# A change to a kernel

A Trainium2 kernel in raw Bass. Each change is traced through the code before it is run; then its result is given, and at the end why.

## The inputs

From the reference program:

~~~python
D_MODEL = 1024
BATCH = 1
SEQ = 256
DEPTH = 1
N_MEM = 256
ML_HEADS = 4
ML_DQK = 128
ML_DV = 256
ML_CHUNK = 64
ML_CONV = 4
FX_HEADS = 8
FX_DH = 128
FX_BLOCK = 128
CA_HEADS = 4
CA_DH = 256
N_EXPERTS = 32
TOP_K = 4
D_FF = D_MODEL
SWIGLU_LIMIT = 7.0
SWIGLU_ALPHA = 1.702
EPS = 1e-5
N_BRANCH = 3
ML_QK_W = ML_HEADS * ML_DQK
ML_V_W = ML_HEADS * ML_DV
FX_W = FX_HEADS * FX_DH
CA_W = CA_HEADS * CA_DH
BRANCH_W = 1024
SPLITS = (ML_QK_W, ML_QK_W, ML_V_W, ML_HEADS, ML_HEADS, ML_V_W,
          FX_W, FX_W, FX_W, FX_HEADS, CA_W, N_BRANCH * D_MODEL)
D_IN_PROJ = 2 * ML_QK_W + 2 * ML_V_W + 2 * ML_HEADS + 3 * FX_W + FX_HEADS + CA_W + N_BRANCH * D_MODEL
kernel_name = "hybrid_mlstm_fox_memxattn_moe"
_drawn_inputs = setup_inputs
def setup_inputs(seed: int = 0) -> dict:
    key = jax.random.key(seed)
    ks = jax.random.split(key, 24)
    f32 = jnp.float32
    nrm = lambda k, shape, s: jax.random.normal(k, shape, f32) * s
    Ld = DEPTH
    return {
        "x": nrm(ks[0], (BATCH, SEQ, D_MODEL), 1.0),
        "mem": nrm(ks[1], (BATCH, N_MEM, D_MODEL), 1.0),
        "norm_mix": 1.0 + nrm(ks[2], (Ld, D_MODEL), 0.1),
        "w_in": nrm(ks[3], (Ld, D_MODEL, D_IN_PROJ), D_MODEL ** -0.5),
        "b_ml_gates": jnp.concatenate([nrm(ks[4], (Ld, ML_HEADS), 0.1),
                                       3.0 + nrm(ks[5], (Ld, ML_HEADS), 0.5)], axis=-1),
        "conv_ml": nrm(ks[6], (Ld, ML_CONV, 2 * ML_QK_W), ML_CONV ** -0.5),
        "ml_head_norm": 1.0 + nrm(ks[7], (Ld, ML_V_W), 0.1),
        "b_fx_gate": 1.0 + nrm(ks[8], (Ld, FX_HEADS), 0.5),
        "norm_mem": 1.0 + nrm(ks[9], (Ld, D_MODEL), 0.1),
        "w_mem_kv": nrm(ks[10], (Ld, D_MODEL, 2 * CA_W), D_MODEL ** -0.5),
        "w_branch": nrm(ks[11], (Ld, N_BRANCH, BRANCH_W, D_MODEL), BRANCH_W ** -0.5),
        "w_out": nrm(ks[12], (Ld, D_MODEL, D_MODEL), D_MODEL ** -0.5),
        "norm_moe": 1.0 + nrm(ks[13], (Ld, D_MODEL), 0.1),
        "w_router": nrm(ks[14], (Ld, D_MODEL, N_EXPERTS), D_MODEL ** -0.5),
        "b_router": nrm(ks[15], (Ld, N_EXPERTS), 0.01),
        "w_exp_in": nrm(ks[16], (Ld, N_EXPERTS, D_MODEL, 2 * D_FF), D_MODEL ** -0.5),
        "b_exp_in": nrm(ks[17], (Ld, N_EXPERTS, 2 * D_FF), 0.01),
        "w_exp_out": nrm(ks[18], (Ld, N_EXPERTS, D_FF, D_MODEL), D_FF ** -0.5),
        "b_exp_out": nrm(ks[19], (Ld, N_EXPERTS, D_MODEL), 0.01),
        "norm_final": 1.0 + nrm(ks[20], (D_MODEL,), 0.1),
    }
def setup_inputs(seed=0):
    import zlib
    import numpy as np
    out = dict(_drawn_inputs(seed))
    spreads = {}
    factors = {'b_exp_in': 8.0, 'b_exp_out': 8.0}
    for name, (base, spread) in spreads.items():
        noise = np.random.default_rng([zlib.crc32(name.encode()), seed]).standard_normal(out[name].shape)
        drawn = base * np.exp(spread * noise) if base else spread * noise
        out[name] = __import__('jax').numpy.asarray(drawn.astype(out[name].dtype))
    for name, factor in factors.items():
        out[name] = (out[name] * factor).astype(out[name].dtype)
    return out
~~~

## The kernel

This version passes the check below. Parts that the changes do not touch are left out, as marked.

~~~python
import concourse.bass as bass
from concourse import mybir
from contextlib import ExitStack
F32 = mybir.dt.float32
F32R = mybir.dt.float32r
I32 = mybir.dt.int32
U32 = mybir.dt.uint32
ALU = mybir.AluOpType
ACT = mybir.ActivationFunctionType
AX = mybir.AxisListType
P = 128
D = 1024
KT = D // P
S = 256
TT = S // P
ML_H, ML_DV = 4, 256
FX_H, CA_H = 8, 4
NE, TOPK, FF = 32, 4, 1024
EPS = 1e-5
LIMIT, ALPHA = 7.0, 1.702
FX_SCALE = float(128) ** -0.5
# ... lines 22 to 26 left out
W1, W2 = 2 * FF // UW, D // UW
# ... lines 28 to 36 left out
UNITS = [(name, kind, j) for name, kind in SEGMENTS for j in range(2)]
SLOTS = [(name, kind, j, half) for name, kind, j in UNITS for half in range(2)]
ON_DVE = {"b0", "b1", "b2", "out"}
# ... lines 40 to 85 left out
def act_drains(i):
    return sum(SLOTS[n][0] not in ON_DVE for n in range(i + 1))
def dve_drains(i):
    return sum(SLOTS[n][0] in ON_DVE for n in range(i + 1))
def build(nc, x, mem, norm_mix, w_in, b_ml_gates, conv_ml, ml_head_norm, b_fx_gate, norm_mem,
# ... lines 91 to 93 left out
    with ctx:
        def sb(name, shape, dt=F32):
            return ctx.enter_context(nc.sbuf_tensor(name, shape, dt))
        def sem(name):
            return ctx.enter_context(nc.semaphore(name))
        bank = [ctx.enter_context(nc.psum_tensor(f"bank{b}", [P, 512], F32)) for b in range(8)]
        xs = sb("xs", [P, TT, D])
# ... lines 101 to 103 left out
        fxv = sb("fxv", [P, TT, D])
# ... lines 105 to 108 left out
        gfin = sb("gfin", [P, D])
        ident = sb("ident", [P, P])
        before = sb("before", [P, P])
# ... lines 112 to 124 left out
        br = sb("br", [P, NE])
        ss = sb("ss", [P, 2, 4])
        sq = sb("sq", [P, 2])
        std = sb("std", [P, 2, 4])
        rstd = sb("rstd", [P, 2, 4])
        cF = sb("cF", [12, S])
        mrun = sb("mrun", [4, S])
        acol = sb("acol", [P, TT, 4])
        floor = sb("floor", [P, TT, 4])
        p_a = sb("p_a", [P, 512])
        p_b = sb("p_b", [P, 512])
        p_t = sb("p_t", [P, 512])
        negmax = sb("negmax", [P, 2])
        esum = sb("esum", [P, 2])
        rsum = sb("rsum", [P, 2])
        den = sb("den", [P, TT, 4])
        rden = sb("rden", [P, TT, 4])
        fac = sb("fac", [P, TT, 4])
        msq = sb("msq", [P, TT, 4])
        tT = fxqT
        tn = fxv
        b2rows = fxkT[:, :, :].rearrange("p c s -> p (c s)")[0:NE, 0:D]
        square_dump = [fxkT[:, 4 * t:4 * t + 4, :].rearrange("p c s -> p (c s)") for t in range(TT)]
        moe_a = fxqT[:, :, :].rearrange("p c s -> p (c s)")
        moe_b = fxkT[:, :, :].rearrange("p c s -> p (c s)")
        got = moe_a[:, 0:512]
        gotT = moe_a[:, 512:1024].rearrange("p (q h c) -> p q h c", q=4, h=2)
# ... lines 152 to 157 stand in the diff
        selW = sb("selW", [P, TT, 2, CAP])
        logits = sb("logits", [P, TT, NE])
        top = sb("top", [P, TT, 8])
        topi = sb("topi", [P, TT, 8], U32)
        topf = sb("topf", [P, TT, 8])
        topw = sb("topw", [P, TT, TOPK])
        hot = p_b[:, 0:256].rearrange("p (t j e) -> p t j e", t=TT, j=TOPK)
        mask = sb("mask", [P, TT, NE])
        comb = sb("comb", [P, TT, NE + 2])
        rank = sb("rank", [P, TT, NE + 2])
        combT = p_b[0:NE, 256:512]
        most = sb("most", [P, 1], I32)
        mixing = ExitStack()
        def part(name, shape, dt=F32):
            return mixing.enter_context(nc.sbuf_tensor(name, shape, dt))
        ring = [part(f"ring{b}", [P, KT, UW]) for b in range(RING)]
        big_b = part("big_b", [P, 2 * D])
        caqT = big_b[:, :].rearrange("p (c s) -> p c s", c=KT)
        fpre, fabs, fexp, fln, lf, grow, arow_, mrow_ = (big_b[0:12, S * n:S * (n + 1)] for n in range(8))
        ipre = grow[0:4, :]
        arow = arow_[0:4, :]
        mrow = mrow_[0:4, :]
        big_e = part("big_e", [P, TT * ML_H * (ML_DV + 1)])
        mval = big_e[:, :].rearrange("p (t h v) -> p t h v", t=TT, h=ML_H)
        vm = big_e[:, 0:2 * D].rearrange("p (t d) -> p t d", t=TT)
        pick = part("pick", [12, 12, P])
        fxmask = part("fxmask", [P, 384])
        big_a = part("big_a", [P, 2 * (D + 4)])
        xn = big_a[:, 0:2 * D].rearrange("p (t d) -> p t d", t=TT)
        num = big_a[:, :].rearrange("p (t h v) -> p t h v", t=TT, h=ML_H)
        gsig = big_a[:, 0:2 * D].rearrange("p (c s) -> p c s", c=KT)
        big_f = part("big_f", [P, 2 * D])
# ... lines 190 to 213 left out
        router_in, b1_in, b2_in, final_in, out_sent = (sem(n) for n in ("router_in", "b1_in", "b2_in", "final_in", "out_sent"))
        consts = sem("consts")
        pool_step = sem("pool_step")
        proj_done = sem("proj_done")
        act_drained, dve_drained = sem("act_drained"), sem("dve_drained")
        filled = {b: sem(f"bank{b}_filled") for b in range(4, 8)}
        drained = {b: sem(f"bank{b}_drained") for b in range(4, 8)}
        squares = sem("squares")
        std_ready = sem("std_ready")
        scaled = sem("scaled")
        ml_ready = sem("ml_ready")
        pre_zero = sem("pre_zero")
        conv_sum, conv_sig, qk_ready = sem("conv_sum"), sem("conv_sig"), sem("qk_ready")
        gate_lin, gate_log, gates_ready = sem("gate_lin"), sem("gate_log"), sem("gates_ready")
        act_step = sem("act_step")
        col_ready = sem("col_ready")
        ml_arg, ml_exp, ml_masked = sem("ml_arg"), sem("ml_exp"), sem("ml_masked")
        ml_num, ml_ms, ml_std, ml_y = sem("ml_num"), sem("ml_ms"), sem("ml_std"), sem("ml_y")
        max_ready, exp_ready, prob_ready, pt_ready, y_ready = (sem(n) for n in ("max_ready", "exp_ready", "prob_ready", "pt_ready", "y_ready"))
        dve_step = sem("dve_step")
        tT_ready, logits_done, topm_ready, topw_exp = (sem(n) for n in ("tT_ready", "logits_done", "topm_ready", "topw_exp"))
        mask_ready, rank_done, route_ready, comb_turned, combT_ready = (sem(n) for n in ("mask_ready", "rank_done", "route_ready", "comb_turned", "combT_ready"))
        bias_done = sem("bias_done")
        sel_ready, selW_ready, gather_done, got_ready = (sem(n) for n in ("sel_ready", "selW_ready", "gather_done", "got_ready"))
        got_turned, gotT_ready, pick_ready, act_turned, act_ready = (sem(n) for n in ("got_turned", "gotT_ready", "pick_ready", "act_turned", "act_ready"))
        sq_ready, rstd_ready = sem("sq_ready"), sem("rstd_ready")
        b1_zero, round_end = sem("b1_zero"), sem("round_end")
# ... lines 241 to 247 stand in the diff
                    "caq": C_CQ, "g0": C_G, "g1": C_G + D, "g2": C_G + 2 * D}
            if name in base:
                m, c = w_in[0], base[name]
            elif name in ("mk", "mv"):
                m, c = w_mem_kv[0], D * (name == "mv")
            elif name == "out":
                m, c = w_out[0], 0
            else:
                m, c = w_branch[0, int(name[1])], 0
            return m[:, c + UW * j:c + UW * (j + 1)].rearrange("(k p) n -> p k n", p=P)
        def for_rounds(eng, body):
            eng.wait_ge(route_ready, 1)
            busiest = eng.value_load(most[0:1, 0:1], min_val=0, max_val=S)
            body(0, first=True)
            with eng.If(busiest > CAP):
                with eng.Fori(1, ROUNDS) as r:
                    with eng.If(busiest > r * CAP):
                        body(r)
        @block.sync
        def _(sp):
            for t in range(TT):
                sp.dma_start(xs[:, t, :], x[0, P * t:P * (t + 1), :]).then_inc(x_in[t], 16)
            sp.dma_start(rows[16:24, :], norm_moe[0].rearrange("(r n) -> r n", n=P)).then_inc(rows_in, 16)
            sp.dma_start(rows[24:32, :], ml_head_norm[0].rearrange("(r n) -> r n", n=P)).then_inc(rows_in, 16)
            sp.dma_start(rows[32:64, :], conv_ml[0].rearrange("j (r n) -> (j r) n", n=P)).then_inc(rows_in, 16)
            for u, (name, kind, j) in enumerate(UNITS):
                b = u % RING
                if u >= RING:
                    sp.wait_ge(weights_split, 2 * (u - RING) + 2)
                if u == 0:
                    src = unit_source(name, j)
                    sp.dma_start(ring[b][:, :, 0:HW], src[:, :, 0:HW]).then_inc(first_half_in, 16)
                    sp.dma_start(ring[b][:, :, HW:UW], src[:, :, HW:UW]).then_inc(weights_in[b], 16)
                else:
                    sp.dma_start(ring[b][:, :, :], unit_source(name, j)).then_inc(weights_in[b], 16)
                if u == 0:
                    wv = w_in[0].rearrange("(k p) n -> p k n", p=P)
                    sp.dma_start(wg[:, :, 0:4], wv[:, :, C_F:C_F + 4]).then_inc(gatew_in, 16)
                    sp.dma_start(wg[:, :, 4:12], wv[:, :, C_FF:C_FF + 8]).then_inc(gatew_in, 16)
                    sp.dma_start(wg[:, :, 12:16], wv[:, :, C_I:C_I + 4]).then_inc(gatew_in, 16)
                    sp.dma_start(bI[:, :], b_ml_gates[0, 0:4].rearrange("(a n) -> a n", n=1)).then_inc(gateb_in, 16)
                    sp.dma_start(bF[0:4, :], b_ml_gates[0, 4:8].rearrange("(a n) -> a n", n=1)).then_inc(gateb_in, 16)
                    sp.dma_start(bF[4:12, :], b_fx_gate[0].rearrange("(a n) -> a n", n=1)).then_inc(gateb_in, 16)
                if u == 1:
                    sp.dma_start(mems[:, :, :], mem[0].rearrange("(t p) d -> p t d", p=P)).then_inc(mem_in, 16)
            def load_w1(e, p, j):
                w = w_exp_in[0, e:e + 1] if isinstance(e, int) else w_exp_in[0, bass.ds(e, 1)]
                part_, low = j // 2, D // 2 * (j % 2)
                src = w[:, low:low + D // 2, FF * part_:FF * (part_ + 1)].rearrange("e (k p) n -> p (e k) n", p=P)
                sp.dma_start(w1_buf[p][j][:, :, :], src).then_inc(w1_in[p][j], 16)
            def load_w2(e, j):
                w = w_exp_out[0, e:e + 1] if isinstance(e, int) else w_exp_out[0, bass.ds(e, 1)]
                src = w[:, FF // 2 * j:FF // 2 * (j + 1), :].rearrange("e (k p) n -> p (e k) n", p=P)
                sp.dma_start(w2_buf[j][:, :, :], src).then_inc(w2_in[j], 16)
            def load_w1_after(pair, e, p):
                for j in range(W1):
                    sp.wait_ge(w1_used[p][j], pair)
                    load_w1(e, p, j)
            def load_w2_after(n, e):
                for j in range(W2):
                    sp.wait_ge(w2_used[j], n)
# ... lines 309 to 311 left out
                    load_w1_after(pair, e + p, p)
                    load_w2_after(pair * 2 + p, e + p)
            sp.wait_ge(proj_done, FIRST["caq"] + 11)
            for j in range(RING, W1):
                load_w1(0, 0, j)
            sp.wait_ge(dve_drained, dve_drains(FIRST["b2"] + 3))
            sp.wait_ge(proj_done, FIRST["b2"] + 4)
            for j in range(W2):
                load_w2(0, j)
            for u in range(len(UNITS) - RING, len(UNITS)):
                sp.wait_ge(weights_split, 2 * u + 2)
                load_w1(0, 0, u % RING)
            sp.wait_ge(proj_done, len(SLOTS))
            for j in range(W1):
                load_w1(1, 1, j)
            with sp.Fori(0, AHEAD) as m:
                for p in range(2):
                    load_w1_after(m + 1, m * 2 + 2 + p, p)
                    load_w2_after(m * 2 + 1 + p, m * 2 + 1 + p)
            load_w2_after(2 * AHEAD + 1, 2 * AHEAD + 1)
            with sp.Fori(AHEAD + 1, NE // 2) as m:
                load_pair(m, m * 2)
            sp.wait_ge(route_ready, 1)
            busiest = sp.value_load(most[0:1, 0:1], min_val=0, max_val=S)
            with sp.If(busiest > CAP):
                with sp.Fori(1, ROUNDS) as r:
                    with sp.If(busiest > r * CAP):
# ... lines 339 to 345 stand in the diff
        def _(pool):
            pool.memset(eps[:, :], EPS).then_inc(consts, 1)
            pool.memset(ident[:, :], 0.0).then_inc(pool_step, 1)
            pool.memset(before[:, :], 1.0).then_inc(pool_step, 1)
            pool.memset(fxmask[:, :], 0.0).then_inc(pool_step, 1)
            pool.memset(pick[:, :, :], 0.0).then_inc(pool_step, 1)
            pool.memset(ones[:, :], 1.0).then_inc(consts, 1)
            pool.memset(mval[:, :, :, ML_DV:ML_DV + 1], 1.0).then_inc(consts, 1)
            pool.wait_ge(pool_step, 4)
            pool.affine_select(out=ident[:, :], in_=ident[:, :], compare_op=ALU.not_equal, fill=1.0,
                               base=0, pattern=[[-1, P]], channel_multiplier=1).then_inc(consts, 1)
            pool.affine_select(out=before[:, :], in_=before[:, :], compare_op=ALU.is_gt, fill=0.0,
                               base=0, pattern=[[1, P]], channel_multiplier=-1).then_inc(consts, 1)
            pool.affine_select(out=pick[:, :, :], in_=pick[:, :, :], compare_op=ALU.not_equal, fill=-1.0,
                               base=0, pattern=[[-1, 12], [0, P]], channel_multiplier=1).then_inc(consts, 1)
            for c in (0, 256):
                pool.affine_select(out=fxmask[:, c:c + P], in_=fxmask[:, c:c + P], compare_op=ALU.is_ge,
                                   fill=-1e30, base=0, pattern=[[-1, P]], channel_multiplier=1).then_inc(consts, 1)
            pool.iota(slots_f[:, :], [[1, CAP * (ROUNDS + 1)]], base=0, channel_multiplier=0,
                      allow_small_or_imprecise_dtypes=True).then_inc(consts, 1)
            for h in range(ML_H):
                pool.wait_ge(ml_exp, h + 1)
                for n, c in enumerate((0, 256)):
                    pool.affine_select(out=p_b[:, c:c + P], in_=p_b[:, c:c + P], compare_op=ALU.is_ge,
                                       fill=0.0, base=0, pattern=[[1, P]],
                                       channel_multiplier=-1).then_inc(ml_masked, 1)
            pool.wait_ge(qk_ready, 4)
# ... lines 373 to 375 left out
        def _(act):
# ... lines 377 to 382 left out
            def square_sums(src, n, loaded):
# ... lines 384 to 387 left out
                act.activation(std[:, :, 0:1], ss[:, :, 0:1], ACT.Sqrt, bias=eps[:, 0:1],
                               scale=1.0 / D).then_inc(std_ready, 1)
            def round_turned(hi, user, g):
                for q in range(4):
                    act.wait_ge(filled[4 + q], turn(4 + q, (user, q)))
                    for c in range(2):
                        ins = act.activation(hi[:, 2 * q + c, :], bank[4 + q][:, S * c:S * (c + 1)], ACT.Copy,
                                             scale=g[:, 2 * q + c:2 * q + c + 1])
                    ins.then_inc(turned_rounded, 1)
            def round_weights(i):
                if i >= len(SLOTS):
# ... lines 399 to 406 left out
                act.activation(w_hi[i % 2][:, :, :], ring[u % RING][:, :, HW * (i % 2):HW * (i % 2 + 1)],
                               ACT.Copy).then_inc(weights_rounded, 1)
            act.wait_ge(consts, 1)
            warm(ACT.Sqrt)
            square_sums(xs, 0, x_in)
# ... lines 412 to 417 left out
            def drain(i):
                name, kind, j, half = SLOTS[i]
                if name in ON_DVE:
                    return
                act.wait_ge(proj_done, i + 1)
                src = pair = bank[i % 4][:, :].rearrange("p (c s) -> p c s", c=2)
                c0, col = 4 * j + 2 * half, UW * j + HW * half
                fun, scale = ACT.Copy, 1.0
                if name == "mlqk":
                    dst, src = pre[:, c0:c0 + 2, 3:S + 3], pair
                elif name == "mlv":
                    dst = mval[:, :, 2 * j + half, 0:ML_DV]
                elif name == "mlo":
                    dst, fun = sig_o[:, :, col:col + HW], ACT.Sigmoid
                elif name == "fxq":
                    dst, src, scale = fxqT[:, c0:c0 + 2, :], pair, FX_SCALE
                elif name == "fxk":
                    dst, src = fxkT[:, c0:c0 + 2, :], pair
                elif name == "fxv":
                    dst = fxv[:, :, col:col + HW]
                elif name == "mk":
                    dst, src = kmT[:, c0:c0 + 2, :], pair
                elif name == "mv":
                    dst = vm[:, :, col:col + HW]
                elif name == "caq":
                    dst, src = caqT[:, c0:c0 + 2, :], pair
                else:
                    if name in ("g1", "g2"):
                        act.wait_ge(dve_drained, 4 * int(name[1]))
                    dst, src, fun = gsig[:, c0:c0 + 2, :], pair, ACT.Sigmoid
                act.activation(dst, src, fun, scale=scale).then_inc(act_drained, 1)
# ... lines 449 to 451 left out
            def gate_logs():
# ... lines 453 to 455 left out
                act.activation(fexp, fabs, ACT.Exp, scale=-1.0).then_inc(act_step, 1)
                act.wait_ge(act_step, 2)
                act.activation(fln, fexp, ACT.Ln, bias=1.0).then_inc(gate_log, 1)
            def gate_columns():
                act.wait_ge(filled[5], turn(5, ("gcol", 0)))
                col = bank[5][:, 0:16].rearrange("p (w t h) -> p w t h", w=2, t=TT)
                act.activation(acol[:, :, :], col[:, 0], ACT.Copy)
                act.activation(floor[:, :, :], col[:, 1], ACT.Exp, scale=-1.0).then_inc(drained[5], 1)
# ... lines 464 to 469 left out
            def ml_values(h):
                for t in range(TT):
# ... lines 472 to 474 left out
                    act.activation(num[:, t, h, :], bank[6 + t][:, 0:ML_DV + 1],
                                   ACT.Copy).then_inc(drained[6 + t], 1)
            p_scr = [fxv[:, t, ML_DV * h:ML_DV * (h + 1)] for t in range(TT) for h in range(ML_H)]
            def ml_norm():
                act.wait_ge(ml_ms, 1)
                act.activation(std[:, :, :], msq[:, :, :], ACT.Sqrt, bias=eps[:, 0:1],
                               scale=1.0 / ML_DV).then_inc(ml_std, 1)
# ... lines 482 to 489 left out
            def fx_turn(h):
# ... lines 491 to 493 left out
                act.activation(p_t[:, 0:384], bank[5][:, 0:384], ACT.Copy).then_inc(drained[5], 1)
            def fx_values(h):
                act.wait_ge(filled[6], turn(6, ("fx_o", h)))
                act.activation(yfxT[:, h, :], bank[6][:, 0:S], ACT.Copy).then_inc(drained[6], 1)
            def ca_scores(h):
# ... lines 499 to 501 left out
                for t in range(TT):
                    ins = act.activation(p_b[:, S * t:S * (t + 1)], bank[4][:, S * t:S * (t + 1)], ACT.Exp,
                                         bias=negmax[:, t:t + 1], scale=CA_SCALE, accum_out=esum[:, t:t + 1])
                    ins.then_inc(drained[4] if t else exp_ready, 1)
            def ca_turn(h):
# ... lines 507 to 509 left out
                act.activation(p_t[:, :], bank[5][:, :], ACT.Copy).then_inc(drained[5], 1)
            def ca_values(h):
                act.wait_ge(filled[6], turn(6, ("ca_o", h)))
                act.activation(ycaT[:, 2 * h:2 * h + 2, :], bank[6][:, :].rearrange("p (c s) -> p c s", c=2),
                               ACT.Copy).then_inc(drained[6], 1)
# ... lines 515 to 519 left out
            def split_fx():
                act.wait_ge(proj_done, FIRST["b0"] + 4)
                act.activation(o_hi[:, :, :], yfxT[:, :, :], ACT.Copy).then_inc(o_rounded, 1)
            def split_ca():
                act.wait_ge(proj_done, FIRST["b1"] + 4)
                act.activation(o_hi[:, :, :], ycaT[:, :, :], ACT.Copy).then_inc(o_rounded, 1)
            def square_out(q):
                act.wait_ge(dve_drained, dve_drains(FIRST["out"] + q))
                for t in range(TT):
                    act.activation(sq_dump[:, t, q, :], xs[:, t, HW * q:HW * (q + 1)], ACT.Square,
# ... lines 530 to 536 left out
            for i in range(len(SLOTS)):
                if i != LAST_B2:
                    round_weights(i + 2)
                drain(i)
                if SLOTS[i][0] == "b2":
                    act.wait_ge(dve_drained, dve_drains(i))
                    c0 = 2 * (i - FIRST["b2"])
                    act.activation(h_hi[:, c0:c0 + 2, :], merged[:, c0:c0 + 2, :], ACT.Copy).then_inc(o_rounded, 1)
# ... lines 545 to 555 left out
                if i == 44:
                    act.wait_ge(proj_done, 45)
                    act.dma_start(gfin[:, :], norm_final.partition_broadcast(P)).then_inc(final_in, 16)
# ... lines 559 to 563 left out
            act.activation(std[:, :, 0:1].rearrange("p t o -> p (t o)"), sq[:, :], ACT.Sqrt, bias=eps[:, 0:1],
                           scale=1.0 / D).then_inc(std_ready, 1)
# ... lines 566 to 570 left out
            act.activation(tn[:, 1, :], xs[:, 1, :], ACT.Copy, scale=rstd[:, 1, 0:1]).then_inc(scaled_act, 1)
            def keep_gathered(k):
                act.wait_ge(gather_done, k)
                act.activation(got, bank[2][:, :], ACT.Copy).then_inc(got_ready, 1)
            def expert(r, n):
                act.wait_ge(gate_ready, n + 1)
                act.activation(sig, gate, ACT.Sigmoid, scale=ALPHA).then_inc(sig_ready, 1)
                keep_gathered(n + r + 2)
                act.wait_ge(selT_done, n + 1)
                act.activation(selWT, bank[6][:, 0:S].rearrange("p (t n) -> p t n", t=TT),
                               ACT.Copy).then_inc(selWT_ready, 1)
                act.wait_ge(act_turned, n + 1)
                act.activation(aT, bank[4][:, :].rearrange("p (q h c) -> p q h c", q=4, h=2),
                               ACT.Copy).then_inc(aT_ready, 1)
                act.wait_ge(w2_used[1], n + 1)
                act.activation(yS, bank[5][:, :], ACT.Copy).then_inc(yS_ready, 1)
            def experts(r, first=False):
                keep_gathered(r * (NE + 1) + 1)
                if first:
                    act.wait_ge(comb_turned, 1)
                    act.activation(combT, bank[7][0:NE, 0:S], ACT.Copy).then_inc(combT_ready, 1)
                with act.Fori(0, NE // 2) as m:
                    for p in range(2):
                        expert(r, r * NE + m * 2 + p)
                act.wait_ge(got_ready, (r + 1) * (NE + 1))
                act.sem_inc(round_end, 1)
            for_rounds(act, experts)
            warm(ACT.Sqrt)
            act.wait_ge(moe_end, 1)
            for t in range(TT):
# ... lines 601 to 606 stand in the diff
            def step(ins):
                steps[0] += 1
                ins.then_inc(dve_step, 1)
                dve.wait_ge(dve_step, steps[0])
            def scale_rows(src, dst, n):
                dve.wait_ge(std_ready, n + 1)
                step(dve.reciprocal(rstd[:, :, 0:1], std[:, :, 0:1]))
                for t in range(TT):
                    dve.tensor_scalar(dst[:, t, :], src[:, t, :], rstd[:, t, 0:1], None, ALU.mult).then_inc(scaled, 1)
            def split_turned(hi, lo, user, g, done):
                for q in range(4):
                    dve.wait_ge(turned_rounded, 4 * done + q + 1)
                    for c in range(2):
                        ins = dve.scalar_tensor_tensor(
                            out=lo[:, 2 * q + c, :], in0=bank[4 + q][:, S * c:S * (c + 1)],
                            scalar=g[:, 2 * q + c:2 * q + c + 1], in1=hi[:, 2 * q + c, :].bitcast(F32),
                            op0=ALU.mult, op1=ALU.subtract)
                    ins.then_inc(drained[4 + q], 1)
            def split_weights(i):
                if i >= len(SLOTS):
                    return
                dve.wait_ge(weights_rounded, i + 1)
                dve.tensor_tensor(w_lo[i % 2][:, :, :], ring[i // 2 % RING][:, :, HW * (i % 2):HW * (i % 2 + 1)],
                                  w_hi[i % 2][:, :, :].bitcast(F32), ALU.subtract).then_inc(weights_split, 1)
            dve.memset(pre[:, :, 0:3], 0.0).then_inc(pre_zero, 1)
            scale_rows(xs, xn, 0)
            dve.wait_ge(filled[7], turn(7, ("rows", 0)))
# ... lines 634 to 638 left out
            def drain(i):
                name, kind, j, half = SLOTS[i]
                if name not in ON_DVE:
                    return
                dve.wait_ge(proj_done, i + 1)
                if name == "out":
                    cut = xs[:, :, UW * j + HW * half:UW * j + HW * (half + 1)]
                    dve.tensor_tensor(cut, bank[i % 4][:, :].rearrange("p (t c) -> p t c", t=TT), cut,
                                      ALU.add).then_inc(dve_drained, 1)
                    return
                c0 = 4 * j + 2 * half
                pair = bank[i % 4][:, :].rearrange("p (c s) -> p c s", c=2)
                if c0 == 0:
                    dve.wait_ge(act_drained, act_drains(i))
                if name == "b0":
                    dve.tensor_tensor(merged[:, c0:c0 + 2, :], pair, gsig[:, c0:c0 + 2, :], ALU.mult).then_inc(dve_drained, 1)
                    return
                step(dve.tensor_tensor(gsig[:, c0:c0 + 2, :], pair, gsig[:, c0:c0 + 2, :], ALU.mult))
                dve.tensor_tensor(merged[:, c0:c0 + 2, :], merged[:, c0:c0 + 2, :], gsig[:, c0:c0 + 2, :],
                                  ALU.add).then_inc(dve_drained, 1)
            def conv(i):
# ... lines 660 to 664 left out
                for tap in range(4):
                    for c in range(2):
# ... lines 667 to 669 left out
                        if tap == 0:
                            ins = dve.tensor_scalar(a, src, w, None, ALU.mult)
                        else:
                            ins = dve.scalar_tensor_tensor(out=a, in0=src, scalar=w, in1=a, op0=ALU.mult, op1=ALU.add)
                        ins.then_inc(conv_sum, 1)
                    dve.wait_ge(conv_sum, 8 * i + 2 * tap + 2)
            def conv_silu(i):
                dve.wait_ge(conv_sig, i + 1)
                dve.tensor_tensor(qkT[:, 2 * i:2 * i + 2, :], p_a[:, :].rearrange("p (c s) -> p c s", c=2),
                                  p_b[:, :].rearrange("p (c s) -> p c s", c=2), ALU.mult).then_inc(qk_ready, 1)
# ... lines 680 to 682 left out
            def gates():
                dve.wait_ge(gateb_in, 48)
                dve.wait_ge(filled[4], turn(4, ("gates", 0)))
                step(dve.tensor_scalar(ipre, bank[4][0:4, S:2 * S], bI[:, 0:1], None, ALU.add))
                dve.tensor_scalar(fpre, bank[4][0:12, 0:S], bF[:, 0:1], None, ALU.add).then_inc(gate_lin, 1)
            def gate_sums():
                dve.wait_ge(gate_lin, 1)
                dve.wait_ge(gate_log, 1)
                step(dve.scalar_tensor_tensor(out=lf, in0=fpre, scalar=0.0, in1=fln,
                                              op0=ALU.min, op1=ALU.subtract))
                dve.wait_ge(consts, ALL_CONSTS)
                step(dve.memset(fabs, 1.0))
                step(dve.tensor_tensor_scan(cF[:, :], fabs, lf, 0.0, ALU.mult, ALU.add))
                step(dve.tensor_tensor(arow[:, :], ipre, cF[0:4, :], ALU.subtract))
                step(dve.tensor_tensor_scan(mrun[:, :], arow[:, :], arow[:, :], 0.0, ALU.max, ALU.max))
# ... lines 698 to 700 left out
            def ml_scores(h):
# ... lines 702 to 712 left out
                dve.scalar_tensor_tensor(out=p_t[:, 0:384], in0=bank[4][:, 0:384], scalar=ML_SCALE,
                                         in1=p_b[:, 0:384], op0=ALU.mult, op1=ALU.mult).then_inc(drained[4], 1)
            def ml_norm():
# ... lines 716 to 718 left out
                step(dve.tensor_scalar(den[:, :, :], num[:, :, :, ML_DV:ML_DV + 1].rearrange("p t h o -> p t (h o)"),
                                       -1.0, None, ALU.mult))
                step(dve.tensor_tensor(den[:, :, :], num[:, :, :, ML_DV:ML_DV + 1].rearrange("p t h o -> p t (h o)"),
                                       den[:, :, :], ALU.max))
                step(dve.tensor_tensor(den[:, :, :], den[:, :, :], floor[:, :, :], ALU.max))
                step(dve.reciprocal(rden[:, :, :], den[:, :, :]))
                step(dve.tensor_tensor(msq[:, :, :], ss[:, :, :], rden[:, :, :], ALU.mult))
                dve.tensor_tensor(msq[:, :, :], msq[:, :, :], rden[:, :, :], ALU.mult).then_inc(ml_ms, 1)
                dve.wait_ge(ml_std, 1)
                step(dve.reciprocal(fac[:, :, :], std[:, :, :]))
                step(dve.tensor_tensor(fac[:, :, :], fac[:, :, :], rden[:, :, :], ALU.mult))
                dve.wait_ge(act_drained, act_drains(FIRST["mlo"] + 3))
                for t in range(TT):
                    for h in range(ML_H):
                        v = num[:, t, h, 0:ML_DV]
                        dve.scalar_tensor_tensor(out=v, in0=v, scalar=fac[:, t, h:h + 1],
                                                 in1=sig_o[:, t, ML_DV * h:ML_DV * (h + 1)],
                                                 op0=ALU.mult, op1=ALU.mult).then_inc(ml_y, 1)
# ... lines 737 to 744 left out
            def turn_out(q):
                b = OUT_BANKS[q]
                dve.wait_ge(filled[b], turn(b, ("moe", q)))
                for c in range(2):
                    ins = dve.tensor_scalar(tT[:, 2 * q + c, :], bank[b][:, S * c:S * (c + 1)],
                                            g_moe[:, 2 * q + c:2 * q + c + 1], None, ALU.mult)
                ins.then_inc(drained[b], 1)
            def normalise(cuts):
                step(dve.reciprocal(rsum[:, :], esum[:, :]))
                for t, (a, b) in enumerate(cuts):
                    dve.tensor_scalar(p_b[:, a:b], p_b[:, a:b], rsum[:, t:t + 1], None, ALU.mult).then_inc(prob_ready, 1)
            def fx_scores(h):
                dve.wait_ge(filled[4], turn(4, ("fx_s", h)))
                dve.tensor_tensor(p_a[:, 0:384], bank[4][:, 0:384], fxmask[:, :], ALU.add).then_inc(drained[4], 1)
                dve.wait_ge(drained[4], turn(4, ("fx_s", h)))
                step(dve.tensor_reduce(negmax[:, 0:1], p_a[:, 0:128], AX.X, ALU.max, negate=True))
                dve.tensor_reduce(negmax[:, 1:2], p_a[:, 128:384], AX.X, ALU.max, negate=True).then_inc(max_ready, 1)
                dve.wait_ge(exp_ready, 2 * h + 2)
                normalise(((0, 128), (128, 384)))
            def ca_scores(h):
                dve.wait_ge(filled[4], turn(4, ("ca_s", h)))
                step(dve.tensor_reduce(negmax[:, :], bank[4][:, :].rearrange("p (t m) -> p t m", t=TT), AX.X, ALU.max))
                dve.tensor_scalar(negmax[:, :], negmax[:, :], -CA_SCALE, None, ALU.mult).then_inc(max_ready, 1)
                dve.wait_ge(exp_ready, 2 * FX_H + h + 1)
                dve.wait_ge(drained[4], turn(4, ("ca_s", h)))
                normalise(((0, 256), (256, 512)))
            work = dict(conv=conv, conv_silu=conv_silu, gate_tokens=gate_tokens, gates=gates, gate_sums=gate_sums, mem_turn=mem_turn,
                        ml_scores=ml_scores, ml_norm=ml_norm,
# ... lines 773 to 781 stand in the diff
                    dve.tensor_tensor(h_lo[:, c0:c0 + 2, :], merged[:, c0:c0 + 2, :],
                                      h_hi[:, c0:c0 + 2, :].bitcast(F32), ALU.subtract).then_inc(o_split, 1)
                if i == LAST_B2:
                    split_weights(i + 2)
                for name, *arg in STAGES.get(i, []):
                    if name in work:
                        work[name](*arg)
                if i == 1:
                    scale_rows(mems, xn, 1)
            turn_out(3)
            dve.wait_ge(squares, 2 * 2 + 2 * 4)
            dve.tensor_reduce(sq[:, :], ss[:, :, :], AX.X, ALU.add).then_inc(sq_ready, 1)
            dve.wait_ge(std_ready, 3)
            dve.reciprocal(rstd[:, :, 0:1], std[:, :, 0:1]).then_inc(rstd_ready, 1)
            dve.wait_ge(rstd_ready, 1)
            dve.wait_ge(router_in, 32)
            for t in range(TT):
                dve.wait_ge(logits_done, t + 1)
                step(dve.scalar_tensor_tensor(out=logits[:, t, :], in0=bank[t][:, 0:NE], scalar=rstd[:, t, 0:1],
                                              in1=br[:, :], op0=ALU.mult, op1=ALU.add))
                step(dve.max(top[:, t, :], logits[:, t, :]))
                step(dve.max_index(topi[:, t, :], top[:, t, :], logits[:, t, :]))
            step(dve.tensor_copy(topf[:, :, :], topi[:, :, :]))
            dve.tensor_scalar(negmax[:, :], top[:, :, 0:1].rearrange("p t o -> p (t o)"), -1.0, None,
                              ALU.mult).then_inc(topm_ready, 1)
            step(dve.tensor_tensor(hot[:, 0], slots_f[:, 0:NE].unsqueeze(1).to_broadcast([P, TOPK, NE]),
                                   topf[:, 0, 0:TOPK].unsqueeze(2).to_broadcast([P, TOPK, NE]), ALU.is_equal))
            step(dve.tensor_tensor(hot[:, 1], slots_f[:, 0:NE].unsqueeze(1).to_broadcast([P, TOPK, NE]),
# ... lines 810 to 812 left out
            dve.tensor_scalar(tn[:, 0, :], xs[:, 0, :], rstd[:, 0, 0:1], None, ALU.mult).then_inc(scaled, 1)
            dve.memset(comb[:, :, NE:NE + 2], 0.0)
            step(dve.memset(rank[:, :, NE:NE + 2], -1.0))
            dve.wait_ge(topw_exp, 2)
            step(dve.reciprocal(rsum[:, :], esum[:, :]))
            dve.wait_ge(mask_ready, 1)
            for t in range(TT):
                step(dve.tensor_scalar(topw[:, t, :], topw[:, t, :], rsum[:, t:t + 1], None, ALU.mult))
                step(dve.tensor_tensor(hot[:, t], hot[:, t], topw[:, t, :].unsqueeze(2).to_broadcast([P, TOPK, NE]),
                                       ALU.mult))
            step(dve.tensor_reduce(comb[:, :, 0:NE], hot[:, :, :, :].rearrange("p t j e -> p t e j"), AX.X, ALU.add))
            dve.wait_ge(rank_done, 1)
            counts = bank[3][:, 128:192].rearrange("p (t e) -> p t e", t=TT)
            step(dve.scalar_tensor_tensor(out=rank[:, :, 0:NE], in0=counts, scalar=1.0, in1=mask[:, :, :],
                                          op0=ALU.add, op1=ALU.mult))
            step(dve.tensor_scalar(rank[:, :, 0:NE], rank[:, :, 0:NE], 1.0, None, ALU.subtract))
            dve.tensor_reduce(most[:, :], bank[3][:, 192:224], AX.X, ALU.max).then_inc(route_ready, 1)
            def add_biases():
                for q in range(4):
# ... lines 832 to 834 left out
                    dve.tensor_tensor(xs[:, t, cut], bank[4 + q][:, :], xs[:, t, cut], ALU.add).then_inc(put_added, 1)
                dve.wait_ge(put_added, 4)
# ... lines 837 to 841 left out
            def select_weighted(r, e):
                for t in range(TT):
                    twice = slots_f[:, bass.ds(r * CAP, CAP)].unsqueeze(1).to_broadcast([P, 2, CAP])
                    ins = dve.tensor_scalar(selW[:, t, :, :], twice, rank[:, t, bass.ds(e, 1)],
                                            comb[:, t, bass.ds(e, 1)], ALU.is_equal, ALU.mult)
# ... lines 847 to 849 left out
            def take_turned(k):
                dve.wait_ge(got_turned, k)
                weights = g_moe.rearrange("p (h q) -> p q h", h=2)
                for h in range(2):
                    dve.tensor_tensor(gotT[:, :, h, :],
                                      bank[3][:, :].rearrange("p (q h c) -> p q h c", q=4, h=2)[:, :, h, :],
                                      weights[:, :, h].unsqueeze(2).to_broadcast([P, 4, CAP]),
                                      ALU.mult).then_inc(gotT_ready, 1)
            def expert(r, m, mg, p):
# ... lines 859 to 865 left out
                dve.scalar_tensor_tensor(out=lin, in0=lin, scalar=1.0, in1=gate, op0=ALU.add,
                                         op1=ALU.mult).then_inc(ffn_step, 1)
                dve.wait_ge(ffn_step, n * 2 + 2)
                dve.wait_ge(sig_ready, n + 1)
                dve.tensor_tensor(act_out, lin, sig, ALU.mult).then_inc(act_ready, 1)
                pick_expert(e + 1)
                dve.wait_ge(gather_done, n + r + 2)
                select(r, e + 2)
                dve.wait_ge(selT_done, n + 1)
                select_weighted(r, e + 1)
                take_turned(n + r + 2)
                for q, b in enumerate(PUT_BANKS):
                    t, half = q // 2, q % 2
                    dst = xs[:, t, 512 * half:512 * (half + 1)]
                    dve.wait_ge(put_done, n * 4 + q + 1)
                    dve.tensor_tensor(dst, bank[b][:, :], dst, ALU.add).then_inc(put_added, 1)
            def experts(r, first=False):
                select(r, 0)
                select_weighted(r, 0)
                pick_expert(0)
                dve.wait_ge(gather_done, r * (NE + 1) + 1)
                select(r, 1)
                take_turned(r * (NE + 1) + 1)
                if first:
                    add_biases()
                with dve.Fori(0, NE // 2) as m:
                    for p in range(2):
                        expert(r, m, r * (NE // 2) + m, p)
                dve.wait_ge(sel_ready, (r + 1) * (2 * (NE + 2)))
# ... lines 895 to 909 stand in the diff
            def claim(b, user):
                if turn(b, user) > 1:
                    pe.wait_ge(drained[b], turn(b, user) - 1)
            def turn_rows(src, user):
                for q in range(4):
                    claim(4 + q, (user, q))
                    for c in range(2):
                        for t in range(TT):
                            ins = pe.transpose(bank[4 + q][:, S * c + P * t:S * c + P * (t + 1)],
                                               src(t, 2 * q + c), ident[:, :])
                    ins.then_inc(filled[4 + q], 1)
            pe.wait_ge(consts, ALL_CONSTS)
            pe.wait_ge(rows_in, 80)
            pe.transpose(bank[7][:, 0:64], rows[:, :], ident[0:64, 0:64]).then_inc(filled[7], 1)
            pe.wait_ge(scaled, 2)
            turn_rows(lambda t, c: xn[:, t, P * c:P * (c + 1)], "x")
            def project(i):
                name, kind, j, half = SLOTS[i]
                pe.wait_ge(weights_split, i + 1)
                if i >= 4:
                    if SLOTS[i - 4][0] in ON_DVE:
                        pe.wait_ge(dve_drained, dve_drains(i - 4))
                    else:
                        pe.wait_ge(act_drained, act_drains(i - 4))
                if j == 0 and half == 0:
                    if name in ("mk", "b0"):
                        for q in range(4):
                            pe.wait_ge(drained[4 + q], turn(4 + q, ("mem" if name == "mk" else "ml_y", q)))
# ... lines 938 to 985 left out
            def turn_out(q):
# ... lines 987 to 989 left out
                for c in range(2):
                    for t in range(TT):
                        ins = pe.transpose(bank[b][:, S * c + P * t:S * c + P * (t + 1)],
                                           xs[:, t, P * (2 * q + c):P * (2 * q + c + 1)], ident[:, :])
# ... lines 994 to 1065 left out
            for i in range(len(SLOTS)):
# ... lines 1067 to 1094 left out
            def gather(k):
                pe.wait_ge(sel_ready, k)
                for t in range(TT):
                    ins = both_halves(bank[2], sel[:, t, :], tn[:, t, 0:512], tn[:, t, 512:D], t == 0, t == TT - 1)
# ... lines 1099 to 1107 left out
            def expert(r, mg, p):
# ... lines 1109 to 1123 left out
                pe.wait_ge(put_added, n * 4 + 4)
# ... lines 1125 to 1134 left out
                for j in range(W2):
                    pe.wait_ge(w2_in[j], n * 16 + 16)
                    for k in range(4):
                        w = w2_buf[j][:, k, :]
                        ins = both_halves(bank[5], aT[:, k, j, :], w[:, 0:512], w[:, 512:D], j == 0 and k == 0,
# ... lines 1140 to 1158 left out
            def experts(r, first=False):
# ... lines 1160 to 1169 left out
                pe.wait_ge(put_added, (r + 1) * (4 * NE) + 4)
# ... lines 1171 to 1174 left out
def kernel(**inputs):
# ... lines 1176 to 1184 left out
    args.append(nc.dram_tensor("out_x", (1, S, D), F32, kind="ExternalOutput").ap())
# ... lines 1186 to 1188 left out
~~~

## The check

Each version is built for the chip and then run in the instruction-level simulator with its race detector on. The run must end, and the outputs must be finite and agree with the reference within bounds. A version can fail by a data race, a semaphore race, a deadlock, NaN or inf, wrong values, a read of memory that it has not written, or a refusal by the build. The simulator fills memory that was never written with NaN and refuses most reads of bytes that still belong to an earlier tile. The race detector takes semaphore waits and drains, with what follows from them, as order. Queue order serves between TensorE's matmuls and transposes, except in the row-tile case below; on another engine it does not order a compute instruction's write after an earlier compute instruction's read, whatever the distance. It also counts as data races, when nothing orders them, two engines on one PSUM bank and 32-partition quadrant, reads included; two matmuls from different row tiles of one tiling mode into one bank and quadrant; and two Pool instructions in which different Q7 cores both read or both write the same 16 partitions, the cores being counted from each operand's start partition. A wait on an engine's compute instruction covers its earlier compute instructions. Most reads of SBUF or PSUM bytes last written under another tensor's name are refused, padding included.

## Change 1, to the kernel above

~~~diff
--- before.py
+++ after.py
@@ -152,6 +152,7 @@
         aT = moe_a[:, 1024:1536].rearrange("p (q h c) -> p q h c", q=4, h=2)
         selWT = moe_a[:, 1536:1792].rearrange("p (t n) -> p t n", t=TT)
         gate, lin, sig, act_out = (moe_b[:, 512 * n:512 * (n + 1)] for n in range(4))
+        weighted = [moe_a[:, 0:D], moe_a[:, D:2 * D]]
         yS = p_a[:, :]
         pick_e = sb("pick_e", [P, CAP])
         sel = sb("sel", [P, TT, CAP])
@@ -241,7 +242,9 @@
         selT_done, selWT_ready = sem("selT_done"), sem("selWT_ready")
         gate_ready, sig_ready, ffn_step, aT_ready = (sem(n) for n in ("gate_ready", "sig_ready", "ffn_step", "aT_ready"))
         yS_ready, put_done, put_added = (sem(n) for n in ("yS_ready", "put_done", "put_added"))
-        moe_end, final_std, final_sq, final_ready = (sem(n) for n in ("moe_end", "final_std", "final_sq", "final_ready"))
+        moe_end, final_std, final_sq = (sem(n) for n in ("moe_end", "final_std", "final_sq"))
+        final_scaled, final_rstd = sem("final_scaled"), sem("final_rstd")
+        final_ready = [sem(f"final_ready{t}") for t in range(TT)]
         block = ctx.enter_context(nc.Block())
         def unit_source(name, j):
             base = {"mlqk": C_QK, "mlv": C_V, "mlo": C_O, "fxq": C_FQ, "fxk": C_FK, "fxv": C_FV,
@@ -339,7 +342,7 @@
                         with sp.Fori(0, NE // 2) as m:
                             load_pair(r * (NE // 2) + m, m * 2)
             for t in range(TT):
-                sp.wait_ge(final_ready, t + 1)
+                sp.wait_ge(final_ready[t], 1)
                 sp.dma_start(out[0].rearrange("(t p) d -> p t d", p=P)[:, t, :], tn[:, t, :]).then_inc(out_sent, 16)
             sp.wait_ge(out_sent, 16 * TT)
         @block.gpsimd
@@ -601,6 +604,9 @@
                 act.activation(b1rows[:, D * t:D * (t + 1)], xs[:, t, :], ACT.Square, accum_out=ss[:, t, 0:1]).then_inc(final_sq, 1)
             act.wait_ge(final_sq, 2)
             act.activation(std[:, :, 0:1], ss[:, :, 0:1], ACT.Sqrt, bias=eps[:, 0:1], scale=1.0 / D).then_inc(final_std, 1)
+            act.wait_ge(final_scaled, 2)
+            act.wait_ge(final_rstd, 1)
+            act.activation(tn[:, 1, :], weighted[1], ACT.Copy, scale=rstd[:, 1, 0:1]).then_inc(final_ready[1], 1)
         @block.vector
         def _(dve):
             steps = [0]
@@ -773,9 +779,10 @@
                         ml_turn=ml_turn, fx_scores=fx_scores, ca_scores=ca_scores, split_fx=split_fx,
                         split_ca=split_ca, turn_out=turn_out)
             for i in range(len(SLOTS)):
+                if SLOTS[i][0] in ON_DVE:
+                    drain(i)
                 if i != LAST_B2:
                     split_weights(i + 2)
-                drain(i)
                 if SLOTS[i][0] == "b2":
                     c0 = 2 * (i - FIRST["b2"])
                     dve.wait_ge(o_rounded, 3 + i - FIRST["b2"])
@@ -895,15 +902,18 @@
                 dve.wait_ge(selW_ready, (r + 1) * (2 * (NE + 1)))
                 dve.wait_ge(pick_ready, (r + 1) * (NE + 1))
                 dve.wait_ge(gotT_ready, (r + 1) * (2 * (NE + 1)))
+                dve.wait_ge(put_added, (r + 1) * (4 * NE) + 4)
                 dve.sem_inc(round_end, 1)
             for_rounds(dve, experts)
             dve.memset(negmax[:, :], 0.0).then_inc(moe_end, 1)
-            dve.wait_ge(final_std, 1)
-            step(dve.reciprocal(rstd[:, :, 0:1], std[:, :, 0:1]))
             dve.wait_ge(final_in, 16)
             for t in range(TT):
-                dve.scalar_tensor_tensor(out=tn[:, t, :], in0=xs[:, t, :], scalar=rstd[:, t, 0:1], in1=gfin[:, :],
-                                         op0=ALU.mult, op1=ALU.mult).then_inc(final_ready, 1)
+                dve.tensor_tensor(weighted[t], xs[:, t, :], gfin[:, :], ALU.mult).then_inc(final_scaled, 1)
+            dve.wait_ge(final_std, 1)
+            dve.reciprocal(rstd[:, :, 0:1], std[:, :, 0:1]).then_inc(final_rstd, 1)
+            dve.wait_ge(final_rstd, 1)
+            dve.wait_ge(final_scaled, 2)
+            dve.tensor_scalar(tn[:, 0, :], weighted[0], rstd[:, 0, 0:1], None, ALU.mult).then_inc(final_ready[0], 1)
         @block.tensor
         def _(pe):
             mm = pe.matmul
~~~

### Trace

1. The hunks in order.
   - `weighted` adds two views of `moe_a`, columns 0:1024 and 1024:2048. No new memory.
   - `final_ready` becomes a list of two semaphores; `final_scaled` and `final_rstd` are added.
   - SP waits on `final_ready[t]` at 1 instead of on one count.
   - ACT gains two waits and the write of `tn[:, 1, :]` from `weighted[1]`.
   - The DVE slot loop runs `drain(i)` before `split_weights(i + 2)`, behind the test `in ON_DVE`.
   - DVE `experts` waits `put_added` at `(r + 1) * (4 * NE) + 4`. The tail multiplies by `gfin` first, then by `rstd`, and DVE keeps only `tn[:, 0, :]`.

2. Extent and legality. `moe_a` is `fxqT` flattened, and `tT = fxqT` is filled at `tT[:, 2 * q + c, :]` for eight chunks of 256, so it has 2048 columns. `weighted[1]` ends at 2048, in range. All new operands are fp32-size SBUF views with 128 partitions. The ACT Copy with a `[P, 1]` scale has the form of the earlier `tn[:, 1, :]` write, and a pointer scale is a legal ACTIVATE operand. Net three more semaphores: 2 − 1 from `final_ready` and two new ones. The printed names stay well under the 256 that the Trainium skill gives.

3. Does `weighted` overwrite MoE data still being read? The views hold `got` (0:512), `gotT` (512:1024), `aT` (1024:1536) and `selWT` (1536:1792). Take r = 0, last expert n = 31.
   - `got`: ACT writes it in `keep_gathered(33)` and increments `got_ready`; the transposes that consume it signal `got_turned`. DVE's last `take_turned(n + r + 2)` is `take_turned(33)` and waits `got_turned` at 33, so that last read is over.
   - `gotT`: DVE writes it twice per call, and `dve.wait_ge(gotT_ready, (r + 1) * (2 * (NE + 1)))` is 66, the full count. Earlier TensorE reads of it precede expert 31's put.
   - `aT`: TensorE reads it in `both_halves(bank[5], aT[:, k, j, :], ...)`, before the put product, whose `put_done` DVE waits at 31·4 + 3 + 1 = 128.
   - `selWT`: the put needs the weighted selection; its last TensorE read comes no later than `put_done` 128. The exact put lines are left out.
   A wait on a TensorE instruction covers its earlier ones. ACT's writes of `aT` and `selWT` precede the reads, so the write-after-write pair is ordered by the same chain. This closes with `put_done`.

4. Columns 1792:2048 have no MoE user in the printed views. They last held `tT` for the router, and DVE waits `logits_done` at 1 and 2 long before.

5. Is `xs` complete before `dve.tensor_tensor(weighted[t], xs[:, t, :], gfin[:, :], ALU.mult)`? It was formerly behind `final_std`, which is now waited later. The DRAIN after a DVE op does not make a same-engine read after write safe, as the Trainium skill states on its Vector engine page, so a semaphore is needed. The added wait supplies it: `add_biases` contributes 4 (`dve.wait_ge(put_added, 4)`), each of 32 experts contributes 4, total 4 + 128 = 132; the wait for r = 0 is 1·128 + 4 = 132. For r = 1 it is 260, again the full count. The wait is neither short nor unreachable. The only printed increments are on DVE, so no foreign increment can meet it.

6. `gfin` is loaded by ACT's DMA with 16, and `dve.wait_ge(final_in, 16)` still precedes the multiply.

7. Does ACT's square output meet the new buffers? ACT writes `b1rows[:, D * t:D * (t + 1)]` while DVE may be writing `weighted`. The definition of `b1rows` is left out. It spans 2048 columns and its name and `b1_in` mark it as expert biases live during the MoE. An alias with `moe_a`, whose 0:1792 are rewritten per expert, would have destroyed it, and `fxqT` is exactly 2048 wide. The two are therefore distinct. Both engines read `xs` at once, but neither writes it.

8. DVE tail by values. Two multiplies bring `final_scaled` to 2. `final_std` 1 guards `std`; the reciprocal gives `final_rstd` 1, which DVE itself waits before using `rstd[:, 0, 0:1]`. `final_scaled` 2 guards the reread of `weighted[0]`. ACT waits `final_scaled` 2 and `final_rstd` 1, so `weighted[1]` and `rstd[:, 1, 0:1]` are complete. ACT issues `final_std` before these waits, so there is no cycle: DVE needs `final_std`, ACT then needs `final_rstd`. The old reader of `rstd`, ACT's pre-MoE `tn[:, 1, :]` scaling, is far behind `moe_end` and the gather chain.

9. May `tn` be overwritten? TensorE gathers read `tn`. The last gather is number 33; DVE waits `gather_done` at n + r + 2 = 33 and ACT does so in `keep_gathered(33)`. Both writers are ordered. SP then reads `tn[:, 0, :]` after DVE's `final_ready[0]` and `tn[:, 1, :]` after ACT's `final_ready[1]`, each incremented once. The order of the two sends holds no cycle.

10. Values: `(xs * gfin) * rstd` differs from `(xs * rstd) * gfin` only by rounding. If `fxqT` is not plain fp32 (its line is left out), some rounding is added; the `weighted` values are finite and of ordinary size.

11. Can the DVE reorder deadlock? `drain(i)` waits `proj_done` at i + 1, and `project(i)` waits `weights_split` at i + 1. Slots 0 and 1 are split ahead in an unprinted line, as `split_weights(i + 2)` implies. At i − 1 DVE has already split slot i + 1, so `weights_split` is i + 2, enough. `project(i)` also waits drains of i − 4, already done. At `c0 == 0`, `drain(i)` waits `act_drains(i)`; ACT reaches those in iterations below i, whose `round_weights` goes up to i + 1 and needs no split of i + 2. Ring reloads of units up to i // 2 depend on older splits only.

12. LAST_B2: its split already stood after the `h_lo` work and still does. At the next slot, out0, `project` needs its split, made at LAST_B2 − 1. The following one is made at LAST_B2, before the next drain. No cycle; DVE stages keep their place after the drain.

13. Does a drain lose an order that `split_weights(i + 2)` supplied through `weights_rounded` i + 3? That wait covered ACT's stages of iteration i − 1. Drains touch `gsig`, `merged` and `xs`. `gsig` is guarded by `act_drained`; `merged` in b2 goes to ACT in distinct chunks, and `h_lo` waits `o_rounded`; `square_out` reads columns of finished out slots, while the next drain writes others. The bytes under `merged` are in left-out lines, so an ACT reader there just before b0 cannot be excluded, though `proj_done` and `act_drained` come after most ACT work. `split_weights` itself keeps its wait and only moves later.

14. No certain fault is found. The riskiest new access is DVE's write of `weighted` over `got`, `gotT`, `aT` and `selWT`, closed by the waits on `put_done`, `got_turned` and `gotT_ready`; the `xs` read is closed by `put_added` at 132. The remaining doubt is the earlier drain over unprinted aliases of `merged`. The forecast is a pass.

Verdict before the run: it passes the check (chance of passing: 86 in 100).

### Result

The version passed the check.

## Why change 1 passed

A near version failed with a data race:

~~~text
RaceCondition: Single-core race (core 0)
READ(xs) without proper synchronization with prior op WRITE(xs) which is DVE instruction #790, but this READ is only synchronized with DVE instructions through #789.
Prior Instruction I-1902 : DVE TensorTensor wait:S[put_done]>=R[DVE_tmp_1899] out=[dt.float32@xs_set:[[2048, 128], [1, 512]]] in=[dt.float32@bank7_set:[[512, 128], [1, 512]], dt.float32@xs_set:[[2048, 128], [1, 512]]] op=AluOpType.add  update:S[put_added]++1
[cut]
~~~

From that version to this one:

~~~diff
--- before.py
+++ after.py
@@ -903,4 +903,5 @@
                 dve.wait_ge(pick_ready, (r + 1) * (NE + 1))
                 dve.wait_ge(gotT_ready, (r + 1) * (2 * (NE + 1)))
+                dve.wait_ge(put_added, (r + 1) * (4 * NE) + 4)
                 dve.sem_inc(round_end, 1)
             for_rounds(dve, experts)
~~~

The weakest place is DVE's new early read of `xs`. In the kernel before the change, `dve.wait_ge(final_std, 1)` stood before it. `moe_end` came from a DVE instruction after the put additions, ACT waited for it before squaring `xs`, and `final_std` carried that order back to DVE. The change moves `dve.tensor_tensor(weighted[t], xs[:, t, :], gfin[:, :], ALU.mult)` ahead of that wait.

The line that keeps it right is `dve.wait_ge(put_added, (r + 1) * (4 * NE) + 4)`: 4 from `add_biases` and 4 · 32 from the experts, 132 for round 0. The near version lacks only this line. Its message names I-1902, a DVE add into `xs` that increments `put_added`, as DVE instruction #790, and a read of `xs` synchronized only through #789. The message does not name the reader; it is likely the early multiply.

The rule is the check's, and the message agrees: on DVE a same-engine read after write needs a wait or an explicit drain. The `weighted` views over `moe_a` rest on the waits on `put_done`, `got_turned` and `gotT_ready`; the rewrite of `tn` rests on those on `gather_done`.

On a chip. No chip run of this version is shown, and a pass in the simulator leaves that open.

The trace in hindsight. Step 5 decided it: it named the lost `final_std` order and counted 4 + 128 = 132, the full count, which is the line the near version lacks. Steps 3, 7, 10, 11 and 13 rest partly on left-out lines: the put product, the definitions of `b1rows` and `fxqT`, the first two splits, and the bytes under `merged`. The pass settles these for the simulator run, including the doubt of step 13 about the earlier drain.

To carry over. When DVE work is moved ahead of a cross-engine wait, check whether that wait also ordered DVE's own earlier writes for the moved read, and whether a full-count wait on the writers' semaphore replaces it.
